# A change to a kernel

A Trainium2 kernel in raw Bass. Each change is traced through the code before it is run; then its result is given, and at the end why.

## The inputs

From the reference program:

~~~python
D_MODEL = 1024
BATCH = 1
SEQ = 512
DEPTH = 1
CHUNK = 64
N_META = 16
D_CONV = D_MODEL // 4
CONV_WIDTH = 31
N_Q_HEADS = 8
N_KV_HEADS = 2
HEAD_DIM = 64
D_ATTN = N_Q_HEADS * HEAD_DIM
D_KV = N_KV_HEADS * HEAD_DIM
WINDOW = 128
N_PREV_CHUNKS = WINDOW // CHUNK - 1
N_HGRN_HEADS = 4
HGRN_DIM = 64
D_HGRN = N_HGRN_HEADS * HGRN_DIM
D_MIX = D_CONV + D_ATTN + D_HGRN
IN_SPLITS = (2 * D_CONV, D_ATTN, D_KV, D_KV, D_HGRN, D_HGRN, D_HGRN, D_HGRN)
D_IN_PROJ = 2 * D_CONV + D_ATTN + 2 * D_KV + 4 * D_HGRN
N_GROUPS = 4
EXPERTS_PER_GROUP = 8
N_EXPERTS = N_GROUPS * EXPERTS_PER_GROUP
TOP_K = 2
D_EXPERT = D_MODEL // 4
EPS = 1e-6
kernel_name = "hymba_chunked_conv_swa_hgrn2_hmoe"
_drawn_inputs = setup_inputs
def setup_inputs(seed: int = 0) -> dict:
    key = jax.random.key(seed)
    ks = jax.random.split(key, 24)
    def n(k, shape, scale):
        return scale * jax.random.normal(k, shape, jnp.float32)
    return {
        "x": n(ks[0], (BATCH, SEQ, D_MODEL), 1.0),
        "meta_tokens": n(ks[1], (N_META, D_MODEL), 1.0),
        "mix_norm": 1.0 + n(ks[2], (DEPTH, D_MODEL), 0.02),
        "w_in": n(ks[3], (DEPTH, D_MODEL, D_IN_PROJ), D_MODEL ** -0.5),
        "conv_dw_w": n(ks[4], (DEPTH, CONV_WIDTH, D_CONV), CONV_WIDTH ** -0.5),
        "conv_dw_b": n(ks[5], (DEPTH, D_CONV), 0.02),
        "conv_ln_g": 1.0 + n(ks[6], (DEPTH, D_CONV), 0.02),
        "conv_ln_b": n(ks[7], (DEPTH, D_CONV), 0.02),
        "attn_sinks": n(ks[8], (DEPTH, N_Q_HEADS), 0.5),
        "hgrn_lb_logits": n(ks[9], (DEPTH, D_HGRN), 0.5),
        "hgrn_norm_g": 1.0 + n(ks[10], (DEPTH, D_HGRN), 0.02),
        "w_out": n(ks[11], (DEPTH, D_MIX, D_MODEL), D_MIX ** -0.5),
        "ffn_norm": 1.0 + n(ks[12], (DEPTH, D_MODEL), 0.02),
        "w_router_group": n(ks[13], (DEPTH, D_MODEL, N_GROUPS), D_MODEL ** -0.5),
        "b_router_group": n(ks[14], (DEPTH, N_GROUPS), 0.01),
        "w_router_expert": n(ks[15], (DEPTH, D_MODEL, N_EXPERTS), D_MODEL ** -0.5),
        "b_router_expert": n(ks[16], (DEPTH, N_EXPERTS), 0.01),
        "w_exp_gate": n(ks[17], (DEPTH, N_EXPERTS, D_MODEL, D_EXPERT), D_MODEL ** -0.5),
        "w_exp_up": n(ks[18], (DEPTH, N_EXPERTS, D_MODEL, D_EXPERT), D_MODEL ** -0.5),
        "w_exp_down": n(ks[19], (DEPTH, N_EXPERTS, D_EXPERT, D_MODEL), D_EXPERT ** -0.5),
        "final_norm": 1.0 + n(ks[20], (D_MODEL,), 0.02),
    }
def setup_inputs(seed=0):
    import zlib
    import numpy as np
    out = dict(_drawn_inputs(seed))
    spreads = {}
    factors = {'conv_ln_g': 9.369,
     'conv_ln_b': 3.949,
     'attn_sinks': 15.319,
     'hgrn_norm_g': 11.845,
     'b_router_group': 11.442,
     'b_router_expert': 12.745,
     'final_norm': 8.67,
     'ffn_norm': 2.673}
    for name, (base, spread) in spreads.items():
        noise = np.random.default_rng([zlib.crc32(name.encode()), seed]).standard_normal(out[name].shape)
        drawn = base * np.exp(spread * noise) if base else spread * noise
        out[name] = __import__('jax').numpy.asarray(drawn.astype(out[name].dtype))
    for name, factor in factors.items():
        out[name] = (out[name] * factor).astype(out[name].dtype)
    return out
~~~

## The kernel

This version passes the check below. Parts that the changes do not touch are left out, as marked.

~~~python
import numpy as np
import concourse.bass as bass
from concourse import mybir
from contextlib import ExitStack
F32 = mybir.dt.float32
F32R = mybir.dt.float32r
I32 = mybir.dt.int32
U32 = mybir.dt.uint32
ALU = mybir.AluOpType
ACT = mybir.ActivationFunctionType
AX = mybir.AxisListType.X
P = 128
D = 1024
KT = D // P
SEQ = 512
NT = SEQ // P
META = 16
CHUNK = 64
NC_ = SEQ // CHUNK
TAPS = 31
HD = 64
NQ, NKV = 8, 2
NE, NG, EPG = 32, 4, 8
DE = 256
# ... lines 25 to 32 left out
FAR = 8192
NEG = -1.0e30
C_A, C_GATE, C_Q, C_K, C_V = 0, 256, 512, 1024, 1152
# ... lines 36 to 44 stand in the diff
K_DIST = K_MASK + (len(LEVELS) + 1) * CHUNK
DW = CHUNK + META + P
K_IOTA = K_DIST + NT * DW
# ... lines 48 to 55 stand in the diff
    c[:, K_ID:K_ID + P] = np.eye(P)
    c[:, K_TRI:K_TRI + P] = i[:, None] < i[None, :]
    c[:, K_ONE:K_ONE + P] = 1.0
    c[:, K_MEAN:K_MEAN + P] = 1.0 / 256
    c[:, K_HEAD:K_HEAD + P] = (i[:, None] // HD == i[None, :] // HD) / HD
    c[:, K_RESET:K_RESET + SEQ] = np.arange(SEQ)[None] % CHUNK != 0
# ... lines 62 to 79 left out
def trunk(nc, x, meta_tokens, mix_norm, w_in, conv_dw_w, conv_dw_b, conv_ln_g, conv_ln_b, attn_sinks,
# ... lines 81 to 83 left out
    with ctx:
        mixer_ctx = ExitStack()
        def sb(name, shape, dt=F32, of=ctx):
            return of.enter_context(nc.sbuf_tensor(name, shape, dt))
        def sem(name):
            return ctx.enter_context(nc.semaphore(name))
        bank = [ctx.enter_context(nc.psum_tensor(f"bank{i}", [P, 512], F32)) for i in range(8)]
        area_w = sb("area_w", [P, KT * D_IN])
        area_x = sb("area_x", [P, NT * D])
        cst = sb("cst", [P, K_ALL])
        cols = sb("cols", [P, 78])
# ... lines 95 to 103 left out
        area_h = sb("area_h", [P, KT * (META + SEQ)], of=mixer_ctx)
        area_m = sb("area_m", [P, KT * SEQ], of=mixer_ctx)
        area_g = sb("area_g", [P, 18240], of=mixer_ctx)
        at = [0]
        def cut(area, n, shape=None):
            a = area[:, at[0]:at[0] + n]
            at[0] += n
            return a
        rows = area_m[0:78, 0:P]
        w_in_sb = area_w[:, :].rearrange("p (k n) -> p k n", k=KT)
        w_out_sb = area_w[:, 0:KT * D].rearrange("p (k n) -> p k n", k=KT)
        xs = area_x[:, :].rearrange("p (j d) -> p j d", j=NT)
        hT = area_h[:, :].rearrange("p (k t) -> p k t", k=KT)
        mixT = area_m[:, :].rearrange("p (k t) -> p k t", k=KT)
        TT = META + SEQ
# ... lines 119 to 126 left out
        qb = cut(area_g, 2 * SEQ).rearrange("p (c t) -> p c t", c=2)
# ... lines 128 to 130 left out
        v2 = cut(area_g, NC_ * 128).rearrange("p (c i e) -> p c i e", c=NC_, i=2)
        v2m = cut(area_g, 128).rearrange("p (i e) -> p i e", i=2)
        qT = cut(area_g, 4 * SEQ).rearrange("p (c t) -> p c t", c=4)
        kT = cut(area_g, 2 * TT).rearrange("p (c t) -> p c t", c=2)
        va = cut(area_g, NT * P).rearrange("p (j e) -> p j e", j=NT)
        vp = cut(area_g, NT * P).rearrange("p (j e) -> p j e", j=NT)
        vm = cut(area_g, P)
        zt_flat = cut(area_g, 2 * TT)
        zt = zt_flat.rearrange("p (c t) -> p c t", c=2)
        meta_x = zt_flat[0:META, 0:D]
        gain = cut(area_g, D)
        wr = cut(area_g, KT * (NG + NE)).rearrange("p (k n) -> p k n", k=KT)
        at[0] = 0
        k2 = cut(area_h, NC_ * 128).rearrange("p (c i e) -> p c i e", c=NC_, i=2)
        k2m = cut(area_h, 128).rearrange("p (i e) -> p i e", i=2)
        state = cut(area_h, NC_ * 128).rearrange("p (c i e) -> p c i e", c=NC_, i=2)
        A = cut(area_h, 1024).rearrange("p (c t) -> p c t", c=2)
        osq = cut(area_h, 1024).rearrange("p (c t) -> p c t", c=2)
        at[0] = KT * D + 3 * KT * DE
        sc = [cut(area_w, 4 * DW).rearrange("p (h k) -> p h k", h=4) for _ in range(3)]
        pa = cut(area_w, 512)
        pb = cut(area_w, 512)
        mx = [cut(area_w, 4) for _ in range(3)]
        rs = [cut(area_w, 4) for _ in range(3)]
        es = [cut(area_w, 4) for _ in range(3)]
        assert at[0] <= KT * D_IN
        sig = area_m[:, 2 * SEQ:2 * SEQ + 2 * TT].rearrange("p (c t) -> p c t", c=2)
        ed = [area_m[:, 2 * SEQ:4 * SEQ].rearrange("p (c t) -> p c t", c=2),
              area_m[:, 4 * SEQ:6 * SEQ].rearrange("p (c t) -> p c t", c=2)]
        dm = stat[:, 32:64].rearrange("p (c t) -> p c t", c=2)
        ident = cst[:, K_ID:K_ID + P]
# ... lines 162 to 168 stand in the diff
        d_resid = sem("d_resid")
        sumsq = sem("sumsq"); rstd_ready = sem("rstd_ready"); xn_ready = sem("xn_ready")
        par_T = sem("par_T"); cols_ready = sem("cols_ready")
        xT_done = sem("xT_done"); metaT = sem("metaT"); hT_v = sem("hT_v"); hT_a = sem("hT_a")
        product = sem("product"); evac = sem("evac"); glu_done = sem("glu_done")
        a_step = sem("a_step"); v_step = sem("v_step")
        softplus = sem("softplus"); gates = sem("gates"); kf_ready = sem("kf_ready")
        b_ready = sem("b_ready"); eb_ready = sem("eb_ready"); lev_d = sem("lev_d"); lev_e = sem("lev_e"); lev_w = sem("lev_w")
        kb_ready = sem("kb_ready"); kbT = sem("kbT"); k2_a = sem("k2_a"); k2_v = sem("k2_v")
        u_done = sem("u_done"); state_done = sem("state_done"); g_done = sem("g_done"); g_used = sem("g_used")
        o_done = sem("o_done"); osq_done = sem("osq_done"); ms_done = sem("ms_done"); orstd = sem("orstd"); y_h = sem("y_h")
        conv_done = sem("conv_done"); mean_done = sem("mean_done"); cen_done = sem("cen_done")
# ... lines 181 to 192 stand in the diff
        NR = NG + NE
        logit = cut(area_g, NT * NR).rearrange("p (j n) -> p j n", j=NT)
        glog, gexp = (cut(area_g, NT * NG).rearrange("p (j n) -> p j n", j=NT) for _ in range(2))
        t4, oh4 = (cut(area_g, NT * NG).rearrange("p (j n) -> p j n", j=NT) for _ in range(2))
        ev, t32, oh1, oh2, both, rank = (cut(area_g, NT * NE).rearrange("p (j n) -> p j n", j=NT) for _ in range(6))
        count, extra, incl, first = (cut(area_g, NE) for _ in range(4))
        over = cut(area_g, NE * NTHR).rearrange("p (e m) -> p e m", e=NE)
        over4 = cut(area_g, NT * NTHR).rearrange("p (j m) -> p j m", j=NT)
        gm, gi, m1, i1, m2, i2, gsum, wd, qk, q1, tokf, tokf2 = (cut(area_g, NT) for _ in range(12))
# ... lines 202 to 206 left out
        oproj = sem("oproj"); h2_done = sem("h2_done"); fstat = sem("fstat"); xf_ready = sem("xf_ready")
        d_norm = sem("d_norm"); xfT = sem("xfT"); hfT_a = sem("hfT_a"); hfT_v = sem("hfT_v"); d_rt = sem("d_rt"); d_gain = sem("d_gain")
        logits = sem("logits"); gdiff = sem("gdiff"); gprob = sem("gprob"); ediff = sem("ediff"); eprob = sem("eprob")
        picks = sem("picks"); ranks = sem("ranks"); match = sem("match"); slots = sem("slots"); routed = sem("routed")
        d_raw = [sem(f"d_raw{i}") for i in range(RAW)]
        hi_done = sem("hi_done"); lo_done = sem("lo_done"); piece_used = sem("piece_used")
        d_xg = [sem(f"d_xg{i}") for i in range(XS)]; d_sc = [sem(f"d_sc{i}") for i in range(2)]
        xg_clear = sem("xg_clear"); xT_made = sem("xT_made"); xT_hi = sem("xT_hi"); xT_lo = sem("xT_lo")
        nstep = sem("nstep"); first_sum = sem("first_sum")
        sg_ready = sem("sg_ready"); act_ready = sem("act_ready")
        aT_made = sem("aT_made"); aT_hi = sem("aT_hi"); aT_lo = sem("aT_lo"); y_ready = sem("y_ready")
        col_ready = sem("col_ready")
        m_free = sem("m_free"); m_w = sem("m_w"); m_xg = sem("m_xg"); m_hi = sem("m_hi"); m_lo = sem("m_lo")
        m_xT = sem("m_xT"); m_xhi = sem("m_xhi"); m_xlo = sem("m_xlo"); m_gu = sem("m_gu"); m_sg = sem("m_sg"); m_act = sem("m_act")
        m_aT = sem("m_aT"); m_ahi = sem("m_ahi"); m_alo = sem("m_alo"); m_down = sem("m_down"); m_y = sem("m_y"); m_sc = sem("m_sc")
# ... lines 222 to 234 stand in the diff
        def taken(n):
            return EVAC.index(n) + 1
        def pbank(n):
            return bank[PROD.index(n) % 4]
        def mcols(n):
            return bank[4 + WITH_META.index(n) % 2][:, 0:META]
        def first_rows(w, e, half):
            return e(w).rearrange("(p k) n -> p k n", k=KT)[:, half * (KT // 2):(half + 1) * (KT // 2), :]
        def load_gate_up(sp, e, half, slot, d):
            v = raw[slot].rearrange("p (w k n) -> p w k n", w=2, n=DE)
            sp.dma_start(v[:, 0], first_rows(w_exp_gate, e, half)).then_inc(d, 16)
            sp.dma_start(v[:, 1], first_rows(w_exp_up, e, half)).then_inc(d, 16)
        def load_down(sp, e, slot, d):
            v = raw[slot].rearrange("p (f n) -> p f n", f=2)
            s_ = e(w_exp_down).rearrange("(p f) n -> p f n", f=2)
            for f in range(2):
                sp.dma_start(v[:, f], s_[:, f]).then_inc(d, 16)
# ... lines 252 to 255 left out
        block = mixer_ctx.enter_context(nc.Block())
        @block.sync
        def _(sp):
# ... lines 259 to 268 stand in the diff
            sp.wait_ge(g_done, 14)
            sp.dma_start(xs, x[0].rearrange("(j p) d -> p j d", p=P)).then_inc(d_resid, 16)
            load_gate_up(sp, lambda w: w[0, 0], 0, 0, d_raw[0])
# ... lines 272 to 277 stand in the diff
            sp.wait_ge(d_norm, 16 * NT)
            sp.wait_ge(routed, 1)
        @block.scalar
        def _(act):
            an = [0]
            def step(ins):
# ... lines 284 to 290 stand in the diff
                act.dma_start(rows[70 + 2 * i:72 + 2 * i, :], a[0].rearrange("(c p) -> c p", p=P)).then_inc(d_par, 16)
            act.dma_start(sink[:, :], attn_sinks.to_broadcast([P, NQ])).then_inc(d_sink, 16)
            act.wait_ge(d_cst, 16)
            act.preload_act_table_set("natural_log_exp_and_others")
            for j in [4, 0, 1, 2, 3]:
                rws = META if j == 4 else P
                src = meta_x[:, :] if j == 4 else xs[:, j, :]
                act.wait_ge(d_meta if j == 4 else d_x[j], 16)
# ... lines 299 to 301 left out
                nc.scalar.activation(rstd[0:rws, j:j + 1], rstd[0:rws, j:j + 1], ACT.Exp, scale=-0.5).then_inc(rstd_ready, 1)
# ... lines 303 to 305 left out
            for k in range(1, KT, 2):
                nc.scalar.activation(hT[:, k, META:], bank[k][:, :], ACT.Copy, scale=cols[:, 62 + k:63 + k]).then_inc(hT_a, 1)
            for n in EVAC:
                act.wait_ge(product, made(n))
                src = pbank(n)
                i = int(n[1:]) if n[1:].isdigit() else int(n[-1]) if n[-1].isdigit() else 0
                if n.startswith("gate"):
                    nc.scalar.activation(sig[:, i, 0:META], mcols(n), ACT.Sigmoid).then_inc(a_step, 1); an[0] += 1
                    nc.scalar.activation(sig[:, i, META:], src[:, :], ACT.Sigmoid).then_inc(evac, 1)
                elif n.startswith("hq"):
                    nc.scalar.activation(qf[:, i, :], src[:, :], ACT.Silu).then_inc(evac, 1)
                elif n.startswith("hg"):
                    nc.scalar.activation(mixT[:, 6 + i, :], src[:, :], ACT.Silu).then_inc(evac, 1)
                elif n.startswith("hf"):
                    nc.scalar.activation(zt[:, i, 0:META], mcols(n), ACT.Identity).then_inc(a_step, 1); an[0] += 1
                    nc.scalar.activation(zt[:, i, META:], src[:, :], ACT.Identity).then_inc(evac, 1)
                    if i == 1:
                        act.wait_ge(evac, taken(n))
# ... lines 324 to 327 left out
                        nc.scalar.activation(b, lf, ACT.Ln, bias=one).then_inc(softplus, 1)
                        act.wait_ge(gates, 2)
                        nc.scalar.activation(kf, kf, ACT.Exp, scale=-1.0).then_inc(kf_ready, 1)
                elif n == "k":
                    for g in range(2):
                        for half in range(2):
                            dst, s = slice(half * HD, half * HD + HD), slice(g * HD, g * HD + HD)
                            nc.scalar.activation(kT[dst, g, 0:META], mcols(n)[s, :], ACT.Copy).then_inc(a_step, 1); an[0] += 1
                            last = nc.scalar.activation(kT[dst, g, META:], src[s, :], ACT.Copy)
                            if g == half == 1:
                                last.then_inc(evac, 1)
                            else:
                                last.then_inc(a_step, 1); an[0] += 1
                elif n == "vm":
                    act.wait_ge(pads, 1)
                    for j in range(1, NT):
                        nc.scalar.activation(vp[HD:HD + META, j, :], src[0:META, 0:P], ACT.Copy).then_inc(a_step, 1); an[0] += 1
                    nc.scalar.activation(vm[0:META, :], src[0:META, 0:P], ACT.Copy).then_inc(a_step, 1); an[0] += 1
                    s = src[0:META, P:P + 256].rearrange("p (i h e) -> p i h e", i=2, h=2)
                    nc.scalar.activation(v2m[0:META], s[:, :, 0, :], ACT.Copy).then_inc(a_step, 1); an[0] += 1
                    nc.scalar.activation(v2m[HD:HD + META], s[:, :, 1, :], ACT.Copy).then_inc(evac, 1)
                elif n.startswith("v"):
                    nc.scalar.activation(va[:, i, :], src[:, 0:P], ACT.Copy).then_inc(a_step, 1); an[0] += 1
                    if i + 1 < NT:
                        nc.scalar.activation(vp[0:HD, i + 1, :], src[HD:P, 0:P], ACT.Copy).then_inc(a_step, 1); an[0] += 1
                    s = src[:, P:P + 256].rearrange("p (i h e) -> p i h e", i=2, h=2)
                    for cp in range(2):
                        for hp in range(2):
                            last = nc.scalar.activation(v2[hp * HD:hp * HD + HD, 2 * i + cp, :, :],
                                                        s[cp * HD:cp * HD + HD, :, hp, :], ACT.Copy)
                            if cp == hp == 1:
# ... lines 359 to 374 stand in the diff
            act.wait_ge(kbT, 2)
            for ti in range(2):
                src = bank[5 + ti][:, :].rearrange("p (r h e) -> p r h e", r=4, h=2)
                for hp in range(2):
# ... lines 379 to 393 stand in the diff
                i = u % 3
                for h in range(4):
                    lo = HD if u < 2 else 0
                    nc.scalar.activation(sc[i][:, h, lo:], sc[i][:, h, lo:], ACT.Exp, bias=mx[i][:, h:h + 1],
                                         accum_out=rs[i][:, h:h + 1]).then_inc(a_step, 1); an[0] += 1
                nc.scalar.activation(es[i], es[i], ACT.Exp).then_inc(p_exp, 1)
            def tile_a(u):
                act.wait_ge(pT, u + 1)
                if u >= 1:
                    act.wait_ge(pv, u)
                lo = META if u < 2 else HD + META
                nc.scalar.activation(pa[0:lo, :], bank[5][0:lo, :], ACT.Copy).then_inc(pa_ready, 1)
# ... lines 406 to 419 stand in the diff
                step(nc.scalar.activation(rstd[:, j:j + 1], ss[:, j:j + 1], ACT.Ln, bias=eps, scale=1.0 / D))
                nc.scalar.activation(rstd[:, j:j + 1], rstd[:, j:j + 1], ACT.Exp, scale=-0.5).then_inc(fstat, 1)
            def router_half(j):
                act.wait_ge(xfT, j + 1)
                src = bank[2 * j + 1][:, :].rearrange("p (k t) -> p k t", k=4)
                nc.scalar.activation(mixT[:, 4:8, j * P:(j + 1) * P], src, ACT.Copy).then_inc(hfT_a, 1)
# ... lines 426 to 445 left out
        def _(dve):
            vn = [0]
            def step(ins):
                vn[0] += 1
                ins.then_inc(v_step, 1)
                dve.wait_ge(v_step, vn[0])
# ... lines 452 to 457 left out
            V.memset(vp[:, :, :], 0.0).then_inc(pads, 1)
            dve.wait_ge(par_T, 1)
            V.tensor_copy(cols[:, :], bank[6][:, 0:78]).then_inc(cols_ready, 1)
            dve.wait_ge(cols_ready, 1)
            for n, j in enumerate([4, 0, 1, 2, 3]):
                dve.wait_ge(rstd_ready, n + 1)
                if j == 4:
                    V.tensor_scalar(meta_x[:, :], meta_x[:, :], rstd[0:META, 4:5], None, ALU.mult).then_inc(xn_ready, 1)
                else:
                    V.tensor_scalar(xs[:, j, :], xs[:, j, :], rstd[:, j:j + 1], None, ALU.mult).then_inc(xn_ready, 1)
                if j == 0:
                    dve.wait_ge(metaT, 1)
                    V.tensor_tensor(hT[:, :, 0:META], bank[7][:, 0:P].rearrange("p (k t) -> p k t", k=KT),
                                    cols[:, 62:70].unsqueeze(2).to_broadcast([P, KT, META]), ALU.mult).then_inc(hT_v, 1)
            dve.wait_ge(xT_done, NT)
            for k in range(0, KT, 2):
                V.tensor_scalar(hT[:, k, META:], bank[k][:, :], cols[:, 62 + k:63 + k], None, ALU.mult).then_inc(hT_v, 1)
            dve.wait_ge(evac, taken("gate1"))
            for i in range(2):
                n = f"a{i}"
                dve.wait_ge(product, made(n))
                mark(V.tensor_tensor(glu[:, i, TAPS - 1:TAPS - 1 + META], mcols(n), sig[:, i, 0:META], ALU.mult))
                V.tensor_tensor(glu[:, i, TAPS - 1 + META:], pbank(n)[:, :], sig[:, i, META:], ALU.mult).then_inc(glu_done, 1)
# ... lines 481 to 483 left out
            for t in range(TAPS):
                for i in range(2):
                    src = glu[:, i, META + t:META + t + SEQ]
# ... lines 487 to 489 left out
                    else:
                        dve.wait_ge(v_step, last[i])
                        ins = V.scalar_tensor_tensor(out=mixT[:, i, :], in0=src, scalar=w, in1=mixT[:, i, :],
                                                     op0=ALU.mult, op1=ALU.add)
                        if t == TAPS - 1:
# ... lines 495 to 500 stand in the diff
            dve.wait_ge(gates, 2)
            for i in range(2):
                mark(V.tensor_tensor_scan(b[:, i, 0:META], cst[:, K_ONE:K_ONE + META], lf[:, i, 0:META], 0.0, ALU.mult, ALU.add))
                ins = V.tensor_tensor_scan(b[:, i, META:], cst[:, K_RESET:K_RESET + SEQ], lf[:, i, META:], 0.0, ALU.mult, ALU.add)
# ... lines 505 to 512 left out
            V.tensor_tensor(ed[0].rearrange("p i (c t) -> p i c t", t=CHUNK),
                            bc[:, :, :, CHUNK - 1:CHUNK].to_broadcast([P, 2, NC_, CHUNK]), bc, ALU.subtract).then_inc(lev_d, 1)
            def level_decay(l):
# ... lines 516 to 520 left out
                V.tensor_tensor(e[:, :, :, h:], bl[:, :, :, h:], mid, ALU.subtract).then_inc(lev_d, 1)
            def level_pair(l):
# ... lines 523 to 529 left out
                V.tensor_tensor(w[:, :, :, h:], qq[:, :, :, h:], e[:, :, :, h:], ALU.mult).then_inc(lev_w, 1)
# ... lines 531 to 536 left out
            V.tensor_tensor(kb[:, :, META:], kf[:, :, META:], ed[0], ALU.mult).then_inc(kb_ready, 1)
# ... lines 538 to 545 left out
            for ti in range(2):
                src = bank[5 + ti][:, :].rearrange("p (r h e) -> p r h e", r=4, h=2)
                for hp in range(2):
                    V.tensor_copy(k2[hp * HD:hp * HD + HD, 1::2, ti, :], src[HD:P, :, hp, :]).then_inc(k2_v, 1)
            src = bank[7][0:META, 0:256].rearrange("p (i h e) -> p i h e", i=2, h=2)
            for hp in range(2):
                V.tensor_copy(k2m[hp * HD:hp * HD + META, :, :], src[:, :, hp, :]).then_inc(k2_v, 1)
            dve.wait_ge(u_done, 1)
            step(V.tensor_copy(state[:, 0, :, :], bank[0][:, 0:P].rearrange("p (i e) -> p i e", i=2)))
            for c in range(1, NC_):
                u = bank[c // 4][:, (c % 4) * P:(c % 4) * P + P].rearrange("p (i e) -> p i e", i=2)
                for i in range(2):
                    ins = V.scalar_tensor_tensor(out=state[:, c, i, :], in0=state[:, c - 1, i, :],
                                                 scalar=eb[:, i, c * CHUNK - 1:c * CHUNK], in1=u[:, i, :],
                                                 op0=ALU.mult, op1=ALU.add)
                    if i == 0:
                        mark(ins)
                    elif c < NC_ - 1:
# ... lines 564 to 569 stand in the diff
                dve.wait_ge(g_done, n + 1)
                m = cst[:, K_MASK + l * CHUNK:K_MASK + (l + 1) * CHUNK].unsqueeze(1).to_broadcast([P, NC_, CHUNK])
                g = bank[2 + n % 2][:, :].rearrange("p (c t) -> p c t", t=CHUNK)
                a = A[:, ti, :].rearrange("p (c t) -> p c t", t=CHUNK)
                if n >= 2:
                    dve.wait_ge(g_used, n - 1)
                if l == nl:
# ... lines 577 to 593 stand in the diff
                if u >= 3:
                    dve.wait_ge(pT, u - 2)
                lo = HD if p == 0 else 0
                dist = cst[:, K_DIST + p * DW + lo:K_DIST + (p + 1) * DW]
# ... lines 598 to 602 left out
                if u < 2:
                    dve.wait_ge(d_sink, 16)
# ... lines 605 to 607 left out
                V.tensor_tensor(es[i], mx[i], sink[:, 4 * g:4 * g + 4], ALU.add).then_inc(s_ready, 1)
# ... lines 609 to 621 left out
            def residual(i):
                j, n = i // 2, i % 2
                dve.wait_ge(oproj, i + 1)
# ... lines 625 to 628 left out
            def normed_rows(j):
# ... lines 630 to 633 left out
                V.scalar_tensor_tensor(out=xf[:, j, :], in0=xs[:, j, :], scalar=rstd[:, j:j + 1], in1=gain,
                                       op0=ALU.mult, op1=ALU.mult).then_inc(xf_ready, 1)
            def router_half(j):
                dve.wait_ge(xfT, j + 1)
                src = bank[2 * j][:, :].rearrange("p (k t) -> p k t", k=4)
# ... lines 639 to 644 stand in the diff
                if u >= 3:
                    residual(u - 3)
                if u + 2 < U:
# ... lines 648 to 672 left out
            V.tensor_tensor(gexp, glog, gm.unsqueeze(2).to_broadcast([P, NT, NG]), ALU.subtract).then_inc(gdiff, 1)
# ... lines 674 to 683 left out
            V.tensor_tensor(wd, m2, m1, ALU.subtract).then_inc(ediff, 1)
# ... lines 685 to 738 left out
        def _(pe):
# ... lines 740 to 757 left out
            def freed(n):
# ... lines 759 to 762 left out
                for o in old:
                    if o[0] == "a":
                        pe.wait_ge(glu_done, int(o[1]) + 1)
                    else:
                        pe.wait_ge(evac, taken(o))
            def product_of(n):
                freed(n)
                out_b = pbank(n)
                if n[0] == "v":
                    pe.wait_ge(d_win[5], 16)
                    pe.wait_ge(d_win[6], 16)
                    rws = META if n == "vm" else P
                    t0 = 0 if n == "vm" else META + P * int(n[1])
# ... lines 776 to 779 left out
                else:
                    pe.wait_ge(d_win[LOAD_OF[n.rstrip("0123")]], 16)
# ... lines 782 to 786 left out
                ins.then_inc(product, 1)
# ... lines 788 to 795 left out
            pe.wait_ge(evac, len(EVAC))
            pe.wait_ge(k2_a, 4)
            pe.wait_ge(k2_v, 6)
            for c in range(NC_):
                o = bank[c // 4][:, (c % 4) * P:(c % 4) * P + P].rearrange("p (i e) -> p i e", i=2)
                for ti in range(2):
                    for hp in range(2):
                        s = slice(hp * HD, hp * HD + HD)
                        if c == 0:
                            sm = slice(hp * HD, hp * HD + META)
                            ins = T.matmul(o[s, ti, :], k2m[sm, ti, :], v2m[sm, ti, :], start=True, stop=True)
                        else:
# ... lines 808 to 817 stand in the diff
                ti, l = n % 2, (nl - n // 2)
                if l < nl:
                    pe.wait_ge(lev_w, l + 1)
                if n >= 2:
                    pe.wait_ge(g_used, n - 1)
                for c in range(NC_):
                    for hp in range(2):
                        s = slice(hp * HD, hp * HD + HD)
                        t = slice(c * CHUNK, (c + 1) * CHUNK)
                        if l == nl:
                            kk, qq = kf[s, ti, META + c * CHUNK:META + (c + 1) * CHUNK], qf[s, ti, t]
                        else:
# ... lines 830 to 866 stand in the diff
                if u >= 1:
                    pe.wait_ge(pa_ready, u)
                    pe.wait_ge(pb_ready, u)
                lo = HD if u < 2 else 0
# ... lines 871 to 874 left out
            def values(u):
# ... lines 876 to 880 left out
                for h in range(4):
                    o = bank[4][(h % 2) * HD:(h % 2) * HD + HD, (h // 2) * P:(h // 2 + 1) * P]
                    e = slice(g * HD, g * HD + HD)
                    if p == 0:
                        T.matmul(o, vm[0:META, e], pa[0:META, h * P:(h + 1) * P], start=True, stop=False)
                    else:
# ... lines 887 to 894 stand in the diff
                    pe.wait_ge(y_c, 2)
                if n == 0:
                    pe.wait_ge(y_a, 2 * j + 2)
# ... lines 898 to 904 left out
                ins.then_inc(oproj, 1)
# ... lines 906 to 910 left out
            def router(j):
                if j == 0:
                    pe.wait_ge(d_rt, 64)
                pe.wait_ge(hfT_a, j + 1)
                pe.wait_ge(hfT_v, j + 1)
                for k in range(KT):
# ... lines 917 to 925 stand in the diff
                turn(u)
                if u >= 2:
                    project(u - 2)
# ... lines 929 to 953 left out
                                       block_is[:, k, j, :, :].rearrange("p w b -> p (w b)"),
                                       start=(k == j == 0), stop=(k == 1 and j == NT - 1))
            ins.then_inc(slots, 1)
# ... lines 957 to 962 stand in the diff
            Q.dma_start(rbias[:, NG:], b_router_expert[0:1, :].to_broadcast([P, NE])).then_inc(d_rt, 16)
            Q.dma_start(gain, ffn_norm[0:1, :].to_broadcast([P, D])).then_inc(d_gain, 16)
            Q.dma_start(gain_out, final_norm.rearrange("(a d) -> a d", a=1).to_broadcast([P, D])).then_inc(d_gain, 32)
        mixer_ctx.close()
        split = sb("split", [P, 3, 2, PIECE], F32R)
# ... lines 968 to 1010 left out
        def _(sp):
            def load_step(g, r, only=(0, 1, 2)):
                for c in only:
                    slot = (3 * r + c) % RAW
                    if isinstance(g, int):
                        of = lambda w: w[0, 4 * g + r - (c == 2)]
                    else:
                        of = lambda w: w[0, bass.ds(g * 4 + (r - (c == 2)), 1)].rearrange("a k n -> (a k) n")
                    v = g * 12 + (3 * r + c - RAW)
                    sp.wait_ge(lo_done, through(v))
                    sp.sem_inc(passed, 1)
                    if c < 2:
# ... lines 1023 to 1029 stand in the diff
                for r in range(4):
                    load_step(g, r)
            load_step(NE // 4, 0, (2,))
            more = sp.value_load(tab[0:1, 0:1], min_val=0, max_val=MORE)
# ... lines 1034 to 1054 left out
        def _(act):
# ... lines 1056 to 1060 left out
            def hi(g, r, c):
                v = g * 12 + (3 * r + c)
                slot = (3 * r + c) % RAW
                if isinstance(v, int):
                    act.wait_ge(d_raw[slot], 32 * (v // RAW + (slot != 2)))
# ... lines 1066 to 1072 stand in the diff
                act.wait_ge(xT_made, e + 1)
                for h in range(2):
                    A_.activation(xT[:, u, HI, h * 512:(h + 1) * 512], bank[2 + h][:, :], ACT.Copy).then_inc(xT_hi, 1)
            def a_hi(e):
                act.wait_ge(aT_made, e + 1)
                A_.activation(aT[:, HI, :], bank[4][:, 0:2 * BC], ACT.Copy).then_inc(aT_hi, 1)
            def silu_of(g, r):
# ... lines 1080 to 1083 left out
                A_.activation(sg, bank[r % 2][:, 0:DE], ACT.Silu).then_inc(sg_ready, 1)
            def y_out(g, r):
# ... lines 1086 to 1090 left out
                for h in range(2):
                    A_.activation(yb[u][:, h * 512:(h + 1) * 512], bank[5 + h][:, :], ACT.Copy).then_inc(y_ready, 1)
# ... lines 1093 to 1130 left out
            with act.If(more > 0):
                with act.Fori(0, more) as m:
                    act.wait_ge(m_xT, m + 1)
                    for h in range(2):
                        A_.activation(xT[:, 0, HI, h * 512:(h + 1) * 512], bank[2 + h][:, :], ACT.Copy).then_inc(m_xhi, 1)
# ... lines 1136 to 1393 left out
~~~

## The check

Each version is built for the chip and then run in the instruction-level simulator with its race detector on. The run must end, and the outputs must be finite and agree with the reference within bounds. A version can fail by a data race, a semaphore race, a deadlock, NaN or inf, wrong values, a read of memory that it has not written, or a refusal by the build. The simulator fills memory that was never written with NaN and refuses most reads of bytes that still belong to an earlier tile. The race detector takes semaphore waits and drains, with what follows from them, as order. Queue order serves between TensorE's matmuls and transposes, except in the row-tile case below; on another engine it does not order a compute instruction's write after an earlier compute instruction's read, whatever the distance. It also counts as data races, when nothing orders them, two engines on one PSUM bank and 32-partition quadrant, reads included; two matmuls from different row tiles of one tiling mode into one bank and quadrant; and two Pool instructions in which different Q7 cores both read or both write the same 16 partitions, the cores being counted from each operand's start partition. A wait on an engine's compute instruction covers its earlier compute instructions. Most reads of SBUF or PSUM bytes last written under another tensor's name are refused, padding included.

## Change 1, to the kernel above

~~~diff
--- before.py
+++ after.py
@@ -36,9 +36,11 @@
 C_HQ, C_HF, C_HI, C_HG = 1280, 1536, 1792, 2048
 D_IN = 2304
 K_ID = 0
-K_TRI = K_ID + P
-K_ONE = K_TRI + P
-K_MEAN = K_ONE + P
+K_ONE = K_ID + P
+K_EPS = K_ONE + P
+K_FIRST = K_EPS + 1
+K_TRI = K_FIRST
+K_MEAN = K_TRI + P
 K_HEAD = K_MEAN + P
 K_RESET = K_HEAD + P
 K_MASK = K_RESET + SEQ
@@ -48,8 +50,7 @@
 K_TOK = K_IOTA + P
 K_THR = K_TOK + NT
 NTHR = SEQ // BC - 1
-K_EPS = K_THR + NTHR
-K_ALL = K_EPS + 1
+K_ALL = K_THR + NTHR
 def shape_constants():
     c = np.zeros((P, K_ALL), np.float32)
     i = np.arange(P)
@@ -162,7 +163,7 @@
         eps = cst[:, K_EPS:K_EPS + 1]
         one = cst[:, K_ONE:K_ONE + 1]
         ss, rstd = stat[:, 0:5], stat[:, 5:10]
-        d_cst, d_par, d_meta, d_sink = sem("d_cst"), sem("d_par"), sem("d_meta"), sem("d_sink")
+        d_cst, d_rest, d_par, d_meta, d_sink = sem("d_cst"), sem("d_rest"), sem("d_par"), sem("d_meta"), sem("d_sink")
         d_x = [sem(f"d_x{j}") for j in range(NT)]
         d_win = [sem(f"d_win{i}") for i in range(8)]
         d_wout = [sem("d_wout0"), sem("d_wout1")]
@@ -181,12 +182,13 @@
         csq = sem("csq"); var_done = sem("var_done"); crstd = sem("crstd"); cnorm = sem("cnorm"); y_c = sem("y_c")
         s_done = sem("s_done"); s_ready = sem("s_ready"); p_exp = sem("p_exp"); p_ready = sem("p_ready")
         pT = sem("pT"); pa_ready = sem("pa_ready"); pb_ready = sem("pb_ready"); pv = sem("pv"); y_a = sem("y_a")
-        den = sem("den"); pads = sem("pads")
+        q_made = sem("q_made"); q_out = sem("q_out"); pads = sem("pads")
         PIECE = 2 * KT // 2 * DE
-        RAW = 4
-        piece_at = [KT * D + i * PIECE for i in range(RAW - 1)] + [KT * D_IN - PIECE]
+        RAW = 6
+        piece_at = [KT * D + i * PIECE for i in range(RAW - 1)] + [0]
+        piece_at = [piece_at[i] for i in (0, 1, 2, 4, 3, 5)]
         raw = [area_w[:, a:a + PIECE] for a in piece_at]
-        JUNK = KT * D + 3 * PIECE
+        JUNK = NT * 2 * D
         xf = area_h[:, 0:NT * D].rearrange("p (j d) -> p j d", j=NT)
         ye = [area_w[:, i * NT * D:(i + 1) * NT * D].rearrange("p (j d) -> p j d", j=NT) for i in range(2)]
         at[0] = 0
@@ -222,13 +224,12 @@
         d_ye = [sem(f"d_ye{j}") for j in range(NT)]; summed = sem("summed"); ostat = sem("ostat"); o_ready = sem("o_ready"); d_out = sem("d_out")
         passed = sem("passed")
         PROD = (["gate0", "gate1", "a0", "a1", "hq0", "hq1", "hg0", "hg1", "hf0", "hf1", "k",
-                 "v0", "v1", "v2", "v3", "vm", "q0", "q1", "q2", "q3"])
+                 "v0", "v1", "v2", "v3", "vm"])
         WITH_META = ["gate0", "gate1", "a0", "a1", "hf0", "hf1", "k"]
         COL = {"gate0": C_GATE, "gate1": C_GATE + P, "a0": C_A, "a1": C_A + P, "hq0": C_HQ, "hq1": C_HQ + P,
-               "hg0": C_HG, "hg1": C_HG + P, "hf0": C_HF, "hf1": C_HF + P, "k": C_K,
-               "q0": C_Q, "q1": C_Q + P, "q2": C_Q + 2 * P, "q3": C_Q + 3 * P}
+               "hg0": C_HG, "hg1": C_HG + P, "hf0": C_HF, "hf1": C_HF + P, "k": C_K}
         LOADS = [(C_GATE, 256), (C_A, 256), (C_HQ, 256), (C_HG, 256), (C_HF, 256), (C_K, 256), (C_HI, 256), (C_Q, 512)]
-        LOAD_OF = {"gate": 0, "a": 1, "hq": 2, "hg": 3, "hf": 4, "k": 5, "v": 6, "q": 7}
+        LOAD_OF = {"gate": 0, "a": 1, "hq": 2, "hg": 3, "hf": 4, "k": 5, "v": 6}
         EVAC = [n for n in PROD if n not in ("a0", "a1")]
         def made(n):
             return PROD.index(n) + 1
@@ -259,10 +260,11 @@
             sp.dma_start(meta_x[:, :], meta_tokens).then_inc(d_meta, 16)
             for j in range(NT):
                 sp.dma_start(xs[:, j, :], x[0, j * P:(j + 1) * P, :]).then_inc(d_x[j], 16)
+            sp.dma_start(cst[:, K_FIRST:], table[:, K_FIRST:]).then_inc(d_rest, 16)
             w_v = w_in[0].rearrange("(k p) n -> p k n", p=P)
             for i, (c0, n) in enumerate(LOADS):
                 sp.dma_start(w_in_sb[:, :, c0:c0 + n], w_v[:, :, c0:c0 + n]).then_inc(d_win[i], 16)
-            sp.wait_ge(product, len(PROD))
+            sp.wait_ge(q_made, 4)
             wo_v = w_out[0].rearrange("(k p) n -> p k n", p=P)
             for i in range(2):
                 sp.dma_start(w_out_sb[:, :, i * 512:(i + 1) * 512], wo_v[:, :, i * 512:(i + 1) * 512]).then_inc(d_wout[i], 16)
@@ -272,6 +274,9 @@
             load_gate_up(sp, lambda w: w[0, 0], 1, 1, d_raw[1])
             sp.wait_ge(y_a, 2 * NT)
             load_gate_up(sp, lambda w: w[0, 1], 0, 3, d_raw[3])
+            sp.wait_ge(oproj, 2 * NT)
+            load_gate_up(sp, lambda w: w[0, 1], 1, 4, d_raw[4])
+            load_down(sp, lambda w: w[0, 0], 5, d_raw[5])
             for j in range(NT):
                 sp.wait_ge(xf_ready, j + 1)
                 sp.dma_start(normed[j * P:(j + 1) * P, :], xf[:, j, :]).then_inc(d_norm, 16)
@@ -284,7 +289,7 @@
                 an[0] += 1
                 ins.then_inc(a_step, 1)
                 act.wait_ge(a_step, an[0])
-            act.dma_start(cst[:, :], table).then_inc(d_cst, 16)
+            act.dma_start(cst[:, 0:K_FIRST], table[:, 0:K_FIRST]).then_inc(d_cst, 16)
             act.dma_start(rows[0:62, :], conv_dw_w[0].rearrange("t (c p) -> (t c) p", p=P)).then_inc(d_par, 16)
             act.dma_start(rows[62:70, :], mix_norm[0].rearrange("(c p) -> c p", p=P)).then_inc(d_par, 16)
             for i, a in enumerate((conv_dw_b, conv_ln_g, conv_ln_b, hgrn_norm_g)):
@@ -359,16 +364,13 @@
                                 last.then_inc(evac, 1)
                             else:
                                 last.then_inc(a_step, 1); an[0] += 1
-                else:
-                    nc.scalar.activation(qT[:, i, :], src[:, :], ACT.Copy, scale=HD ** -0.5).then_inc(evac, 1)
                 if n == "k":
                     act.wait_ge(b_ready, 1)
                     nc.scalar.activation(eb, b[:, :, META:], ACT.Exp).then_inc(eb_ready, 1)
                     act.wait_ge(lev_d, 1)
                     nc.scalar.activation(dm, dm, ACT.Exp).then_inc(a_step, 1); an[0] += 1
                     nc.scalar.activation(ed[0], ed[0], ACT.Exp).then_inc(lev_e, 1)
-                if n in ("v0", "v1", "v2", "v3", "vm", "q0"):
-                    l = ("v0", "v1", "v2", "v3", "vm", "q0").index(n)
+                for l in {"v0": [0], "v1": [1], "v2": [2], "v3": [3], "vm": [4, 5]}.get(n, []):
                     act.wait_ge(lev_d, l + 2)
                     e = ed[(l + 1) % 2]
                     nc.scalar.activation(e, e, ACT.Exp).then_inc(lev_e, 1)
@@ -379,15 +381,26 @@
                     nc.scalar.activation(k2[hp * HD:hp * HD + HD, 0::2, ti, :], src[0:HD, :, hp, :], ACT.Copy).then_inc(k2_a, 1)
             act.wait_ge(cen_done, 2)
             nc.scalar.activation(osq, mixT[:, 0:2, :], ACT.Square).then_inc(csq, 1)
+            def queries_out(i):
+                act.wait_ge(q_made, i + 1)
+                nc.scalar.activation(qT[:, i, :], bank[5 + i % 2][:, :], ACT.Copy, scale=HD ** -0.5).then_inc(q_out, 1)
+            queries_out(0)
             act.wait_ge(var_done, 1)
             step(nc.scalar.activation(ed[0][:, 0, :], bank[4][:, :], ACT.Ln, bias=eps))
             nc.scalar.activation(ed[0][:, 0, :], ed[0][:, 0, :], ACT.Exp, scale=-0.5).then_inc(crstd, 1)
-            act.wait_ge(o_done, 2)
+            for i in range(1, 4):
+                queries_out(i)
+            act.wait_ge(cnorm, 2)
+            for i in range(2):
+                nc.scalar.activation(mixT[:, i, :], mixT[:, i, :], ACT.Silu, scale=cols[:, 72 + i:73 + i],
+                                     bias=cols[:, 74 + i:75 + i]).then_inc(y_c, 1)
+            act.preload_act_table_set("natural_log_exp_and_others")
             for ti in range(2):
-                nc.scalar.activation(osq[:, ti, :], bank[ti][:, :], ACT.Square).then_inc(osq_done, 1)
-            act.wait_ge(ms_done, 2)
+                act.wait_ge(o_done, ti + 1)
+                nc.scalar.activation(osq[:, ti, :], bank[5 + ti][:, :], ACT.Square).then_inc(osq_done, 1)
             for ti in range(2):
-                step(nc.scalar.activation(ed[1][:, ti, :], bank[2 + ti][:, :], ACT.Ln, bias=eps))
+                act.wait_ge(ms_done, ti + 1)
+                step(nc.scalar.activation(ed[1][:, ti, :], bank[7 - 3 * ti][:, :], ACT.Ln, bias=eps))
                 nc.scalar.activation(ed[1][:, ti, :], ed[1][:, ti, :], ACT.Exp, scale=-0.5).then_inc(orstd, 1)
             def probs(u):
                 act.wait_ge(s_ready, u + 1)
@@ -406,14 +419,11 @@
             def heads_out(u):
                 act.wait_ge(pv, u + 1)
                 p, g = u // 2, u % 2
+                if u == 0:
+                    act.wait_ge(y_h, 2)
+                    act.wait_ge(cnorm, 2)
                 src = bank[4][:, 0:256].rearrange("p (i t) -> p i t", i=2)
                 nc.scalar.activation(mixT[:, 2 + 2 * g:4 + 2 * g, p * P:(p + 1) * P], src, ACT.Copy).then_inc(y_a, 1)
-            act.wait_ge(y_h, 2)
-            act.wait_ge(cnorm, 2)
-            for i in range(2):
-                nc.scalar.activation(mixT[:, i, :], mixT[:, i, :], ACT.Silu, scale=cols[:, 72 + i:73 + i],
-                                     bias=cols[:, 74 + i:75 + i]).then_inc(y_c, 1)
-            act.preload_act_table_set("natural_log_exp_and_others")
             def second_norm(j):
                 act.wait_ge(h2_done, 2 * j + 2)
                 step(nc.scalar.activation(squares, xs[:, j, :], ACT.Square, accum_out=ss[:, j:j + 1]))
@@ -495,6 +505,7 @@
                             ins.then_inc(conv_done, 1)
                         else:
                             last[i] = mark(ins)
+            dve.wait_ge(d_rest, 16)
             dve.wait_ge(softplus, 1)
             V.scalar_tensor_tensor(out=lf, in0=zt, scalar=0.0, in1=b, op0=ALU.min, op1=ALU.subtract).then_inc(gates, 1)
             V.scalar_tensor_tensor(out=kf, in0=zt, scalar=0.0, in1=b, op0=ALU.max, op1=ALU.add).then_inc(gates, 1)
@@ -564,6 +575,9 @@
                         step(ins)
                     else:
                         ins.then_inc(state_done, 1)
+            dve.wait_ge(mean_done, 1)
+            for i in range(2):
+                V.tensor_tensor(mixT[:, i, :], mixT[:, i, :], bank[7][:, :], ALU.subtract).then_inc(cen_done, 1)
             nl = len(LEVELS)
             for n in range(2 * (nl + 1)):
                 ti, l = n % 2, (nl - n // 2)
@@ -577,17 +591,9 @@
                     V.tensor_tensor(a, g, m, ALU.mult).then_inc(g_used, 1)
                 else:
                     V.copy_predicated(a, m.bitcast(I32), g).then_inc(g_used, 1)
-            dve.wait_ge(mean_done, 1)
-            for i in range(2):
-                V.tensor_tensor(mixT[:, i, :], mixT[:, i, :], bank[7][:, :], ALU.subtract).then_inc(cen_done, 1)
             dve.wait_ge(crstd, 1)
             for i in range(2):
                 V.tensor_tensor(mixT[:, i, :], mixT[:, i, :], ed[0][:, 0, :], ALU.mult).then_inc(cnorm, 1)
-            for ti in range(2):
-                dve.wait_ge(orstd, ti + 1)
-                step(V.tensor_tensor(ed[1][:, ti, :], bank[ti][:, :], ed[1][:, ti, :], ALU.mult))
-                V.scalar_tensor_tensor(out=mixT[:, 6 + ti, :], in0=ed[1][:, ti, :], scalar=cols[:, 76 + ti:77 + ti],
-                                       in1=mixT[:, 6 + ti, :], op0=ALU.mult, op1=ALU.mult).then_inc(y_h, 1)
             def biased(u):
                 dve.wait_ge(s_done, u + 1)
                 p, g, i = u // 2, u % 2, u % 3
@@ -639,6 +645,11 @@
                 V.tensor_copy(mixT[:, 0:4, j * P:(j + 1) * P], src).then_inc(hfT_v, 1)
             U = 2 * NT
             biased(0)
+            for ti in range(2):
+                dve.wait_ge(orstd, ti + 1)
+                step(V.tensor_tensor(ed[1][:, ti, :], bank[5 + ti][:, :], ed[1][:, ti, :], ALU.mult))
+                V.scalar_tensor_tensor(out=mixT[:, 6 + ti, :], in0=ed[1][:, ti, :], scalar=cols[:, 76 + ti:77 + ti],
+                                       in1=mixT[:, 6 + ti, :], op0=ALU.mult, op1=ALU.mult).then_inc(y_h, 1)
             biased(1)
             for u in range(U):
                 normal(u)
@@ -808,10 +819,37 @@
                             ins = T.matmul(o[s, ti, :], k2[s, c - 1, ti, :], v2[s, c - 1, ti, :], start=True, stop=True)
             ins.then_inc(u_done, 1)
             pe.wait_ge(conv_done, 2)
+            pe.wait_ge(d_rest, 16)
             mean = cst[:, K_MEAN:K_MEAN + P]
             for i in range(2):
                 ins = T.matmul(bank[7][:, :], mean, mixT[:, i, :], start=(i == 0), stop=(i == 1))
             ins.then_inc(mean_done, 1)
+            def scores(u):
+                p, g, i = u // 2, u % 2, u % 2
+                if u >= 2:
+                    pe.wait_ge(s_ready, u - 1)
+                for h in range(4):
+                    s = slice((h % 2) * HD, (h % 2) * HD + HD)
+                    q = qT[s, 2 * g + h // 2, p * P:(p + 1) * P]
+                    o = bank[2 * i + h % 2][:, (h // 2) * DW:(h // 2 + 1) * DW]
+                    t0 = META + p * P
+                    if p:
+                        T.matmul(o[:, 0:HD], q, kT[s, g, t0 - CHUNK:t0], start=True, stop=True)
+                    T.matmul(o[:, HD:HD + META], q, kT[s, g, 0:META], start=True, stop=True)
+                    ins = T.matmul(o[:, HD + META:], q, kT[s, g, t0:t0 + P], start=True, stop=True)
+                ins.then_inc(s_done, 1)
+            rest = [(i, k) for i in range(4) for k in range(KT)]
+            def some_queries(count):
+                for i, k in rest[:count]:
+                    if k == 0 and i == 0:
+                        pe.wait_ge(d_win[7], 16)
+                    if k == 0 and i >= 2:
+                        pe.wait_ge(q_out, i - 1)
+                    ins = T.matmul(bank[5 + i % 2][:, :], w_in_sb[:, k, C_Q + i * P:C_Q + (i + 1) * P], hT[:, k, META:],
+                                   start=(k == 0), stop=(k == KT - 1))
+                    if k == KT - 1:
+                        ins.then_inc(q_made, 1)
+                del rest[:count]
             nl = len(LEVELS)
             pe.wait_ge(kf_ready, 1)
             for n in range(2 * (nl + 1)):
@@ -830,37 +868,29 @@
                             kk = qq = lev[l][s, ti, t]
                         ins = T.matmul(bank[2 + n % 2][s, t], kk, qq, start=True, stop=True)
                 ins.then_inc(g_done, 1)
-            pe.wait_ge(csq, 1)
-            for i in range(2):
-                ins = T.matmul(bank[4][:, :], mean, osq[:, i, :], start=(i == 0), stop=(i == 1))
-            ins.then_inc(var_done, 1)
+                some_queries(3)
+                if n == 3:
+                    pe.wait_ge(csq, 1)
+                    for i in range(2):
+                        ins = T.matmul(bank[4][:, :], mean, osq[:, i, :], start=(i == 0), stop=(i == 1))
+                    ins.then_inc(var_done, 1)
             pe.wait_ge(g_used, 2 * (nl + 1))
             pe.wait_ge(state_done, 1)
+            pe.wait_ge(q_out, 4)
+            scores(0)
             for ti in range(2):
                 for c in range(NC_):
                     for hp in range(2):
                         s = slice(hp * HD, hp * HD + HD)
                         t = slice(c * CHUNK, (c + 1) * CHUNK)
-                        T.matmul(bank[ti][s, t], v2[s, c, ti, :], A[s, ti, t], start=True, stop=False)
-                        ins = T.matmul(bank[ti][s, t], state[s, c, ti, :], qb[s, ti, t], start=False, stop=True)
+                        T.matmul(bank[5 + ti][s, t], v2[s, c, ti, :], A[s, ti, t], start=True, stop=False)
+                        ins = T.matmul(bank[5 + ti][s, t], state[s, c, ti, :], qb[s, ti, t], start=False, stop=True)
                 ins.then_inc(o_done, 1)
+            scores(1)
+            pe.wait_ge(crstd, 1)
             for ti in range(2):
                 pe.wait_ge(osq_done, ti + 1)
-                T.matmul(bank[2 + ti][:, :], cst[:, K_HEAD:K_HEAD + P], osq[:, ti, :], start=True, stop=True).then_inc(ms_done, 1)
-            def scores(u):
-                p, g, i = u // 2, u % 2, u % 2
-                if u >= 2:
-                    pe.wait_ge(s_ready, u - 1)
-                for h in range(4):
-                    s = slice((h % 2) * HD, (h % 2) * HD + HD)
-                    q = qT[s, 2 * g + h // 2, p * P:(p + 1) * P]
-                    o = bank[2 * i + h % 2][:, (h // 2) * DW:(h // 2 + 1) * DW]
-                    t0 = META + p * P
-                    if p:
-                        T.matmul(o[:, 0:HD], q, kT[s, g, t0 - CHUNK:t0], start=True, stop=True)
-                    T.matmul(o[:, HD:HD + META], q, kT[s, g, 0:META], start=True, stop=True)
-                    ins = T.matmul(o[:, HD + META:], q, kT[s, g, t0:t0 + P], start=True, stop=True)
-                ins.then_inc(s_done, 1)
+                T.matmul(bank[7 - 3 * ti][:, :], cst[:, K_HEAD:K_HEAD + P], osq[:, ti, :], start=True, stop=True).then_inc(ms_done, 1)
             def turn(u):
                 pe.wait_ge(p_ready, u + 1)
                 i = u % 3
@@ -887,8 +917,6 @@
                         T.matmul(o, vp[0:HD + META, p, e], pa[0:HD + META, h * P:(h + 1) * P], start=True, stop=False)
                     ins = T.matmul(o, va[:, p, e], pb[:, h * P:(h + 1) * P], start=False, stop=True)
                 ins.then_inc(pv, 1)
-            pe.wait_ge(y_h, 2)
-            pe.wait_ge(cen_done, 2)
             def project(i):
                 j, n = i // 2, i % 2
                 if i == 0:
@@ -917,9 +945,8 @@
                     ins = T.matmul(bank[0][:, j * NR:(j + 1) * NR], mixT[:, k, j * P:(j + 1) * P], wr[:, k, :],
                                    start=(k == 0), stop=(k == KT - 1))
                 ins.then_inc(logits, 1)
+            pe.wait_ge(y_h, 2)
             U = 2 * NT
-            scores(0)
-            scores(1)
             for u in range(U):
                 if u + 2 < U:
                     scores(u + 2)
@@ -957,6 +984,7 @@
         @block.gpsimd
         def _(pool):
             Q = nc.gpsimd
+            pool.wait_ge(product, 1)
             Q.dma_start(wr[:, :, 0:NG], w_router_group[0].rearrange("(k p) n -> p k n", p=P)).then_inc(d_rt, 16)
             Q.dma_start(wr[:, :, NG:], w_router_expert[0].rearrange("(k p) n -> p k n", p=P)).then_inc(d_rt, 16)
             Q.dma_start(rbias[:, 0:NG], b_router_group[0:1, :].to_broadcast([P, NG])).then_inc(d_rt, 16)
@@ -1023,7 +1051,6 @@
                         load_gate_up(sp, of, c, slot, d_raw[slot])
                     else:
                         load_down(sp, of, slot, d_raw[slot])
-            load_step(0, 1, (1, 2))
             load_step(0, 2)
             load_step(0, 3)
             with sp.Fori(1, NE // 4) as g:
@@ -1066,7 +1093,7 @@
                     if v >= 3:
                         act.wait_ge(piece_used, through(v - 3))
                 else:
-                    act.wait_ge(d_raw[slot], g * 96 + 32 * ((3 * r + c) // RAW + (slot != 2)))
+                    act.wait_ge(d_raw[slot], g * (32 * 12 // RAW) + 32 * ((3 * r + c) // RAW + (slot != 2)))
                     act.wait_ge(piece_used, through(v - 3))
                 hi_piece(c, slot).then_inc(hi_done, 1)
             def x_hi(e, u):
~~~

### Trace

1. Hunks in order.
 - Constants: K_ONE=128, K_EPS=256, K_FIRST=K_TRI=257, K_MEAN=385; K_ALL shrinks at its end.
 - New semaphores `d_rest`, `q_made`, `q_out`; `den` dropped.
 - RAW 4→6, `piece_at`, `JUNK`.
 - q0..q3 leave PROD, COL and LOAD_OF.
 - sync: second half of `cst`, a `q_made` wait, preloads into raw[4] and raw[5].
 - scalar: split table load, `queries_out`, Silu earlier, output statistics on banks 5, 6, 7, 4.
 - vector: `d_rest` wait, centring before the mask loop, y_h after `biased(0)`.
 - tensor: `scores` and `some_queries` earlier, queries interleaved with the g loop, outputs in banks 5 and 6.
 - gpsimd: a `product` wait.
 - expert block: one `load_step` removed, one wait factor changed.

2. Constants. `cst[:, 0:K_FIRST]` covers ident, ones and eps, which TensorE and ScalarE use after `d_cst`. The other half is awaited by VectorE (`dve.wait_ge(d_rest, 16)`) before the K_RESET scan, and by TensorE before K_MEAN. The two DMAs write disjoint columns. K_MASK and K_DIST reads come later in those engines' streams. The layout closes. Whether omitted code uses `den` cannot be seen.

3. Pieces. PIECE = 2·8//2·256 = 2048. The starts are 8192, 10240, 12288, 16384, 14336, 0. Could raw[4] or raw[5] land on live data? `sc`, `pa`, `pb` and the small columns run from 14336 to 14336+2496+1024+36 = 17892, and `w_out_sb` is 0..8192. Both loads follow `sp.wait_ge(oproj, 2 * NT)` = 8, the last projection, whose wait covers TensorE's earlier reads; the attention work on the score tiles precedes the last projection. raw[3] still waits for `y_a` 8. This closes on the printed lines.

4. Piece counts. v=0,1 are expert 0's halves (slots 0, 1), v=3,4 expert 1's halves (slots 3, 4), v=5 expert 0's down weights (slot 5). All are preloaded with 32 increments each. `load_step(0, 2)` starts at v=6, slot 0. For g=1, v=12 the static form asks 32·(2+1)=96 on slot 0; the dynamic form gives 64+32=96. Slot 2 at v=8 asks 32, its first load. The middle and last trips repeat with 64 per g, two loads a slot. `load_step(NE // 4, 0, (2,))` has v−RAW = 92 and fetches expert 31's down weights. The counts agree. Users of `JUNK` and most of those of `passed` are left out.

5. Loads after the queries. sync waits `q_made` 4 before `w_out_sb` overwrites w_in columns. `q_made` rises on the k=7 matmul of each of four queries, so 4 means all reads of `w_in_sb` are done. raw[0] follows later in the same stream, also behind `g_done` 14. The weight operand is safe. The other query operand, `hT`, needs the same test.

6. Who owns `hT` when the queries run? The matmul reads `hT[:, k, META:]`, where `hT = area_h[:, :].rearrange("p (k t) -> p k t", k=KT)` and `area_h` has 8·528 = 4224 columns. After `at[0] = 0` the same area is cut again:
 - k2: 1024 columns, 0..1024
 - k2m: 128, 1024..1152
 - state: 1024, 1152..2176
 - A: 1024, 2176..3200
 - osq: 1024, 3200..4224
 
 These fill `area_h` exactly. In the old order q0..q3 were products, finished before k2 was evacuated into this area. The new queries run inside the g loop, after `pe.wait_ge(k2_a, 4)` and `pe.wait_ge(k2_v, 6)`.

7. Trip n=0. `some_queries(3)` issues (i=0, k=0), (0,1), (0,2). k=0 reads columns 16..528 and k=1 reads 544..1056. Both lie in k2 or k2m, already overwritten by `nc.scalar.activation(k2[...])` and `V.tensor_copy(k2[...])`. Those writes are ordered before the reads by the k2 waits, so the values are finite but no longer the normalised input. k=2 reads 1072..1584, which contains state[0] at 1152..1280 and state[1], [2] and part of [3].

8. Is the k=2 read ordered with the state writes? VectorE writes `state` after `dve.wait_ge(u_done, 1)`, through c=7, and signals `state_done`. TensorE raises `u_done`, then waits `conv_done`, `d_rest`, `kf_ready` and, for the first query, `d_win[7]`. `conv_done` and `kf_ready` come from work ahead of the state writes. At n=0 l equals nl, so no `lev_w` wait, and no `g_used` wait either. `pe.wait_ge(state_done, 1)` stands only after the whole g loop. In the other direction, nothing makes VectorE wait for `q_made` or `g_done` before the state writes. The read and writes are unordered: SBUF columns 1152..1584, TensorE against VectorE. TensorE queue order does not reach VectorE.

9. Could `g_done` 1 cover it elsewhere? It is raised before the three query matmuls, so it covers none of them. At n=1 the items are k=3, 4, 5. k=4 reads 2128..2640 and k=5 reads 2656..3168, both meeting `A`. VectorE writes `A[:, 0, :]`, columns 2176..2688, after `dve.wait_ge(g_done, 1)`, again with no order against these reads. k=6 and k=7 at n=2 read columns 3184..3696 and 3712..4224, where ScalarE writes `osq` after `cen_done`, while TensorE waits `csq` only at n==3. Three pairs of accesses race.

10. Middle and last query trips. Item 16 (i=2, k=0) falls at n=5 and waits `q_out` 1. ScalarE gives that right after csq, before its `var_done` wait. Item 24 falls at n=8 and waits `q_out` 2, which follows `crstd` and `q_made` 2 (item 15, n=5). Item 31 is in the trip n=10; n=11..13 find `rest` empty. No cycle arises: the n==3 wait for `csq` needs only centring, which VectorE does before the mask loop. Deadlock closes here.

11. Banks. Query banks 5 and 6 are reused at i=2, 3 only after `q_out` 1 and 2, and the outputs use them after `q_out` 4. `scores(0)` takes banks 0 and 1 after `state_done`, and `scores(1)` takes banks 2 and 3 after all `g_used`. Bank 7 for `ms_done` follows centring's read through `osq_done` (ScalarE reached it after cen_done), and bank 4 follows `crstd`. These are ordered. The Trainium skill's PSUM page asks for guarding by bank and quadrant, and the waits supply it.

12. Does another class come first? All names in step 6 are views of the one tensor `area_h`, so no other-tensor refusal applies, and the overwritten bytes hold finite written data. Wrong queries follow as well (step 7), but output comparison comes only at the end of the run. The unordered accesses of steps 8 and 9 are missing edges on every schedule, and the race detector meets them during the run. The forecast is a data race on `area_h`: the late query matmuls read `hT` while `state`, `A` and `osq` are written over it, with wrong values behind it.

Verdict before the run: it fails with a data race (chance of passing: 3 in 100).

### Result

The version failed with a data race.

~~~text
RaceCondition: Single-core race (core 0)
READ(area_h) without proper synchronization with prior op WRITE(area_h) which is DVE instruction #121, but this READ is only synchronized with DVE instructions through #120.
Prior Instruction I-618 : DVE TensorCopy wait:S[u_done]>=1 out=[dt.float32@area_h_set+1152:[[4224, 128], [1, 128]]] in=[dt.float32@bank0_set:[[512, 128], [1, 128]]]  update:S[v_step]++1
Current Instruction I-1462 :  PE Matmult out=[dt.float32@bank5_set:[[512, 128], [1, 512]]] in=[dt.float32@area_h_set+1072:[[4224, 128], [1, 512]], dt.float32@area_w_set+5120:[[18432, 128], [1, 128]]] start_tensor_calc=False stop_tensor_calc=False tile_size=(128, 128) tile_position=(0, 0) 
~~~

## Trying a fix

Steps 6 to 8 already found this: DVE instruction #121 is the `state[:, 0]` copy at `area_h` column 1152, and the PE Matmult is the i=0, k=2 query from column 1072, ordered only through #120. The repair here is to give `k2`, `k2m`, `state`, `A` and `osq` columns other than `hT`'s.

~~~diff
--- before.py
+++ after.py
@@ -142,10 +142,13 @@
         gain = cut(area_g, D)
         wr = cut(area_g, KT * (NG + NE)).rearrange("p (k n) -> p k n", k=KT)
-        at[0] = 0
-        k2 = cut(area_h, NC_ * 128).rearrange("p (c i e) -> p c i e", c=NC_, i=2)
-        k2m = cut(area_h, 128).rearrange("p (i e) -> p i e", i=2)
-        state = cut(area_h, NC_ * 128).rearrange("p (c i e) -> p c i e", c=NC_, i=2)
-        A = cut(area_h, 1024).rearrange("p (c t) -> p c t", c=2)
-        osq = cut(area_h, 1024).rearrange("p (c t) -> p c t", c=2)
+        at[0] = C_K
+        k2 = cut(area_w, NC_ * 128).rearrange("p (c i e) -> p c i e", c=NC_, i=2)
+        k2m = cut(area_w, 128).rearrange("p (i e) -> p i e", i=2)
+        at[0] = KT * D
+        state = cut(area_w, NC_ * 128).rearrange("p (c i e) -> p c i e", c=NC_, i=2)
+        at[0] = 4 * D_IN + C_K
+        A = cut(area_w, 1024).rearrange("p (c t) -> p c t", c=2)
+        at[0] = 5 * D_IN + C_K
+        osq = cut(area_w, 1024).rearrange("p (c t) -> p c t", c=2)
         at[0] = KT * D + 3 * KT * DE
         sc = [cut(area_w, 4 * DW).rearrange("p (h k) -> p h k", h=4) for _ in range(3)]
@@ -271,4 +274,5 @@
             sp.wait_ge(g_done, 14)
             sp.dma_start(xs, x[0].rearrange("(j p) d -> p j d", p=P)).then_inc(d_resid, 16)
+            sp.wait_ge(o_done, 2)
             load_gate_up(sp, lambda w: w[0, 0], 0, 0, d_raw[0])
             load_gate_up(sp, lambda w: w[0, 0], 1, 1, d_raw[1])
~~~

`hT` stays whole until the queries end. The moved views lie between the query strips of `area_w`, at 1024..2176, 8192..9216, 10240..11264 and 12544..13568, over weights whose products are finished. `q_made` 4 guards `k2` against the `w_out` load, the new `o_done` wait guards `state` and `A` against raw[0] and raw[1], and raw[2] arrives only in the expert block. No space is added. Left-out users of `area_w` and a second fault in the six-piece ring are the risks. Chance of passing: 77 in 100.

The patched version passed the check.

The patched version passed, with no race, deadlock or wrong output; it was not run on a chip. `hT` is intact while the late queries read it, so the fault is cured. All five buffers moved together and the `o_done` wait came with them, so no run proves either hunk alone. It gives up the overlap of the raw[0] and raw[1] loads with the output matmuls; the late queries stay.

## Why change 1 failed

The rule is the check's: semaphore waits and drains, with what follows from them, count as order, and the queue order of TensorE does not reach VectorE.

Before the change q0..q3 were ordinary products. `pe.wait_ge(evac, len(EVAC))` stood between them and `u_done`, for which VectorE waits before writing `state`.

A chip is harmed too. The Trainium skill's architecture page calls unsynced concurrent access a real hazard, and the k=0 columns already hold `k2`, so the queries are wrong on any schedule (values not run).

The trace in hindsight. Step 8 decided it, on the aliasing set out in steps 6 and 7. Three statements go wrong. Step 1 says "K_ALL shrinks at its end", but K_MEAN and every later offset rise by one as the final `+ 1` goes, so K_ALL keeps its value. Step 7 is too wide where it says "Both lie in k2 or k2m, already overwritten": k=1 reads 544..1056, and columns 1024..1056 belong to `k2m`, which is written only on partitions 0–15 and 64–79, 32 of 128; the other rows still held `hT`. Columns up to 1024 were overwritten as stated. Step 9 counts too few where it says "Three pairs of accesses race": three buffers race, but in more pairs. The k=3 read at n=1, columns 1600..2112, lies wholly in `state` and has no order with its writes either, and k=4 and k=5 both meet `A`.

The failing run settles the `state` pair. The `A` and `osq` pairs of step 9 were not reported; the code supports them, and the patched version lacks them because those buffers left `area_h`. Step 2's K_MASK reads are printed, while the instruction that reads `dist`, the K_DIST slice, stands in left-out lines. Step 4 left the users of `JUNK` and `passed` open; the patched version keeps the six-piece ring and passes.

To carry over. When matmuls are moved later in a kernel that reuses one SBUF tensor under several views, compute the column ranges of both operands and check which later views have been written by then, and whether a wait orders those writes after the reads.
